# A change to a kernel

A Trainium2 kernel in raw Bass. Each change is traced through the code before it is run; then its result is given, and at the end why.

## The inputs

From the reference program:

~~~python
D_MODEL = 1024
BATCH = 1
SEQ = 1024
DEPTH = 1
CHUNK = 64
EPS = 1e-6
D_MIX = D_MODEL
CONV_K = 4
SSD_HEADS = 8
SSD_HEAD_DIM = 64
SSD_DIM = SSD_HEADS * SSD_HEAD_DIM
SSD_GROUPS = 2
SSD_STATE = 128
SSD_CONV_DIM = SSD_DIM + 2 * SSD_GROUPS * SSD_STATE
ATT_HEADS = 4
ATT_KV_HEADS = 2
ATT_HEAD_DIM = 64
ATT_DIM = ATT_HEADS * ATT_HEAD_DIM
ATT_KV_DIM = ATT_KV_HEADS * ATT_HEAD_DIM
WINDOW = 128
WIN_CHUNKS = WINDOW // CHUNK
GDN_HEADS = 4
GDN_HEAD_K = 64
GDN_HEAD_V = 64
GDN_KDIM = GDN_HEADS * GDN_HEAD_K
GDN_DIM = GDN_HEADS * GDN_HEAD_V
GDN_CONV_DIM = 2 * GDN_KDIM + GDN_DIM
FF = ((8 * D_MODEL // 3 + 255) // 256) * 256
IN_SIZES = (ATT_DIM, ATT_KV_DIM, ATT_KV_DIM,
            SSD_DIM, SSD_CONV_DIM, SSD_HEADS,
            GDN_CONV_DIM, GDN_DIM, GDN_HEADS, GDN_HEADS)
IN_COLS = sum(IN_SIZES)
GRID_W = 64
HEAD_DIM = 64
N_Q_HEADS = 8
N_KV_HEADS = 2
GQA_GROUP = N_Q_HEADS // N_KV_HEADS
ATTN_WIDTH = N_Q_HEADS * HEAD_DIM
Q_BLOCK = 128
CHUNK_2 = 128
def setup_inputs(seed=0):
    out = dict(first_inputs(seed))
    for name, value in second_inputs(seed + 1).items():
        if name != "x":
            out[name + "_2"] = value
    return out
def setup_inputs(seed=0):
    import zlib
    import numpy as np
    out = dict(_drawn_inputs(seed))
    spreads = {}
    factors = {'attn_sinks': 64.0,
     'ssd_conv_b': 5.304,
     'gdn_dt_bias': 33.688,
     'gdn_norm_w': 3.557,
     'norm_gain_2': 3.81,
     'q_gain_2': 8.0,
     'k_gain_2': 8.0,
     'ln_v_gain_2': 8.0,
     'ln_v_bias_2': 33.575,
     'b_spatial_2': 8.0,
     'b_merge_2': 8.0,
     'gdn_A_log': 8.0}
    for name, (base, spread) in spreads.items():
        noise = np.random.default_rng([zlib.crc32(name.encode()), seed]).standard_normal(out[name].shape)
        drawn = base * np.exp(spread * noise) if base else spread * noise
        out[name] = __import__('jax').numpy.asarray(drawn.astype(out[name].dtype))
    for name, factor in factors.items():
        out[name] = (out[name] * factor).astype(out[name].dtype)
    return out
~~~

## The kernel

This version passes the check below. Parts that the changes do not touch are left out, as marked.

~~~python
from contextlib import ExitStack
from itertools import islice
import numpy as np
import concourse.bass as bass
from concourse import mybir
F32 = mybir.dt.float32
F32R = mybir.dt.float32r
BF16 = mybir.dt.bfloat16
I32 = mybir.dt.int32
ALU = mybir.AluOpType
ACT = mybir.ActivationFunctionType
AX = mybir.AxisListType.X
P = 128
T = 1024
NT = T // P
D = 1024
KD = D // P
# ... lines 18 to 24 left out
O2_Q, O2_K, O2_V, O2_GA, O2_U, O2_VI, O2_GB, O2_M = 0, 512, 640, 768, 1280, 1792, 2304, 2816
# ... lines 26 to 49 left out
def weight_units():
    ws, units = [], []
    def add(name, kt, row, pieces, kinds):
        ws.append((name, kt, row, pieces))
        for s, kind in enumerate(kinds):
            units.append(dict(w=len(ws) - 1, kt=kt, sub=s, kind=kind))
# ... lines 56 to 75 left out
    def gate(f):
# ... lines 77 to 84 left out
    for _, _, _, _, parts, _ in DOWN:
        for p in PAIRS:
            ws.append(("ffn_w_down", None, p, parts))
# ... lines 88 to 108 stand in the diff
DOWN = (
    ("M4", [(1, 1)], None, SUB, [(1, 0), (0, 0)], [(0, 0, None), (1, 0, None)]),
# ... lines 111 to 133 left out
def schedule(units):
    by = {u["kind"]: n for n, u in enumerate(units)}
# ... lines 136 to 139 left out
    def run(kinds, after=lambda kd: []):
        for kd in kinds:
            if kd not in begun:
                s.append(("unit", by[kd]))
            s.extend([x for d, x in late if d <= 0])
            late[:] = [(d - 1, x) for d, x in late if d > 0] + list(after(kd))
# ... lines 146 to 170 left out
    def at(kind, c, lv=None):
# ... lines 172 to 212 left out
    for m in range(pairs):
        nxt = m + 1 < pairs
        s += [("a2x", (m, 2))] + [("a2v", (m, 0)), ("a2x", (m, 3))] + exps(2 * m + 4) + [("a2v", (m, 1))] + scores(2 * m + 5)
        s += [("a2x", (m + 1, 0))] * nxt + [("a2v", (m, 2))] + [("a2x", (m + 1, 1))] * nxt
# ... lines 217 to 237 stand in the diff
    s += tk("wo2", (1, 2, 1), (1, 3, 1)) + [("final", 1)]
    return s
def products_of(item):
    kind, a = item
    made = {"sa": ["bc0", "bc1"], "rk": ["kT", "qT"], "rj": ["kq0", "kq1"]}
    if kind in made:
# ... lines 244 to 253 left out
def build_program(nc, a, out):
    ws, units = weight_units()
    unit_of = {u["kind"]: n for n, u in enumerate(units)}
# ... lines 257 to 262 left out
    for it in sched:
# ... lines 264 to 267 left out
    for it in sched:
        kind, j = it
# ... lines 270 to 300 left out
        before = sorted({bank_last[b] for b in range(b0, b0 + width) if b in bank_last})
# ... lines 302 to 308 left out
    for x, it in enumerate(sched):
        kind, j = it
        if kind in ("unit", "half"):
# ... lines 312 to 322 left out
    for it in sched:
        kind, j = it
        if kind in ("unit", "half", "tk"):
# ... lines 326 to 347 left out
        jobs.append(dict(key=key, slot=s0, user=user, freed=[jobs[x]["user"] for x in freed]))
# ... lines 349 to 361 left out
    for it in sched:
# ... lines 363 to 394 left out
    for it in sched:
# ... lines 396 to 401 left out
    z_dram = nc.dram_tensor("z_spill", [T, 768], F32).ap()
    x1_dram = nc.dram_tensor("x1_spill", [T, D], F32).ap()
# ... lines 404 to 409 stand in the diff
        def sem(name):
            return ctx.enter_context(nc.semaphore(name))
        def sbuf(name, shape, kb, dt=F32):
            return nc.alloc_sbuf_tensor_at(name, [P] + list(shape), dt, offset=SBUF_BASE + int(kb * 1024), align_bytes=8)
        hT = [sbuf("h_hi", [KD, T], 0, F32R), sbuf("h_lo", [KD, T], 32, F32R)]
# ... lines 415 to 427 left out
        cols = sbuf("cols", [112], 106)
# ... lines 429 to 451 left out
        av = sbuf("av", [1 + NT, P], 189)
# ... lines 453 to 459 left out
        cacc = [sbuf(f"cacc{i}", [T], 200.5 + 4 * i) for i in range(2)]
        zst = sbuf("zst", [2, 4, P], 208.5)
        sm = [sbuf(f"sm{i}", [NT, 16], 212.5 + 0.5 * i) for i in range(6)]
# ... lines 463 to 519 left out
        bsum = [m1, m4, m3, ca]
# ... lines 521 to 525 left out
        aoT = sbuf("aoT", [4, T], 108)
# ... lines 527 to 529 left out
        st2 = [sbuf(f"st2_{i}", [T], 180 + 4 * i) for i in range(2)]
        st2q = [sbuf(f"st2q_{i}", [T], 108 + 4 * i) for i in range(2)]
# ... lines 532 to 537 left out
        qkg = sbuf("qkg", [2, 64], 216.5)
        Pb = [sbuf(f"Pb{i}", [T], 180 + 4 * i) for i in range(4)]
# ... lines 540 to 560 stand in the diff
        fgb = sbuf("fgb", [D], 172)
        G = [ctx.enter_context(nc.psum_tensor(f"gemm{i}", [P, T], F32)) for i in range(2)]
        S = [ctx.enter_context(nc.psum_tensor(f"side{i}", [P, 512], F32)) for i in range(4)]
        con_loaded, rest_loaded, small_loaded = sem("con_loaded"), sem("rest_loaded"), sem("small_loaded")
        x_loaded = [sem(f"x_loaded{i}") for i in range(NT)]
        raw_loaded = [sem(f"raw_loaded{i}") for i in range(4)]
        w_split = sem("w_split")
        pool_hi = sem("pool_hi")
        gemm_done = [sem(f"gemm_done{i}") for i in range(4)]
        gemm_read = [sem(f"gemm_read{i}") for i in range(4)]
        side_done = [sem(f"side_done{i}") for i in range(4)]
        side_read = [sem(f"side_read{i}") for i in range(4)]
        act_step, dve_step = sem("act_step"), sem("dve_step")
        N = {k: sem(k) for k in (
            "init_done", "ss_ready", "diag_ready", "hi_ready", "conv_acc", "conv_act", "sm_abs", "sm_exp", "inv_done", "x_exp",
            "sm_arg", "beta_ready", "da_ready", "eacs_ready", "prep_done", "att_max", "att_exp", "rec_kb",
            "rec_vn", "rec_S", "mix_ssd", "mix_gdn", "gated", "sq_gdn", "kbv_ready", "resid_done", "d_hi", "d_low", "d_sum", "d_used", "d_copied", "w_sum_v", "rope_done", "gb_used",
# ... lines 578 to 589 stand in the diff
                             "out_stored"))
        def gemm_bank(n):
            b0, end = gemm_use[n][:2]
            return G[b0 // 2][:] if end > b0 else G[b0 // 2][:, b0 % 2 * 512:b0 % 2 * 512 + 512]
        def unit_done(eng, n):
            kd = units[n]["kind"] if not isinstance(n, tuple) else (None,)
            if isinstance(n, tuple) and n[0] == "dm":
                _, i, x = n
# ... lines 598 to 643 left out
        def gemm_product(eng, n):
            eng.wait_ge(gemm_done[gemm_use[n][1]], gemm_use[n][2])
        def gemm_consumed(eng, n):
            eng.wait_ge(gemm_read[gemm_use[n][1]], gemm_use[n][2])
# ... lines 648 to 663 left out
        def mul_weight(j):
            if j[0] == "dm":
                w = job_raw(j)[0]
                op = DOWN[j[1]][3]
                return raw_quarter(w, 0), None if op is None else raw_quarter(w, 1), op
            w = units[j[0]]["w"]
# ... lines 670 to 677 stand in the diff
            return [hT[x][:, r, t] for x in range(2)]
        def comb_of(q, k):
            b11, b12, b21, b22 = (hfull[:, k + 4 * i, 512 * t:512 * t + 512] for i in range(2) for t in range(2))
            x, y, op = [(b11, b22, ALU.add), (b21, b11, ALU.subtract), (b12, b22, ALU.subtract), (b21, b22, ALU.add), (b11, b12, ALU.add)][q]
# ... lines 682 to 686 left out
        def comb_low(eng, q, k):
            eng.wait_ge(N["comb_hi"], 4 * (1, 0, 2, 3, 4).index(q) + k + 1)
            _, _, _, x, dst = comb_of(q, k)
# ... lines 690 to 695 stand in the diff
        def weight_sum(eng, ops, step, who, n, begun):
            if n not in sum_of or sum_of[n]["who"] != who or n in begun:
# ... lines 698 to 706 left out
        def weight_low(eng, ops, who, n):
# ... lines 708 to 712 left out
            ops.tensor_tensor(quarter(wlo, slot), x, quarter(whi, slot), ALU.subtract).then_inc(w_split, 1)
# ... lines 714 to 720 left out
        def side_consumed(eng, key):
            p = prod[key]
            eng.wait_ge(side_read[p % 4], p // 4 + 1)
        class Steps:
# ... lines 725 to 731 left out
            def frees(self, ins, key):
                p = prod[key]
                ins.then_inc(side_read[p % 4], 1)
                self.eng.wait_ge(side_read[p % 4], p // 4 + 1)
# ... lines 736 to 740 left out
            def frees_gemm(self, ins, n):
                ins.then_inc(gemm_read[gemm_use[n][1]], 1)
                self.eng.wait_ge(gemm_read[gemm_use[n][1]], gemm_use[n][2])
# ... lines 744 to 746 left out
        def hslice(c):
            return slice(c * P, (c + 1) * P)
# ... lines 749 to 754 left out
        def mix_gain(k):
            c = None if k < 2 else 102 + k if k < 6 else 108
            return None if c is None else cols[:, c:c + 1]
        def over(ap, m):
# ... lines 759 to 765 stand in the diff
            if r is not None and (r, 0) in prod:
                p = prod[r, 1 if (r, 1) in prod else 0]
                eng.wait_ge(side_done[p % 4], p // 4 + 1)
        tok_items = {"convT", "zT", "avT", "viT", "q2T"}
# ... lines 770 to 796 left out
        def _(sp):
            def load_weights(w):
                name, kt, row, pieces = ws[w]
                if w >= 4:
                    sp.wait_ge(w_split, raw_free[w - 4])
                if kt is None:
                    for q, (m, n) in enumerate(pieces):
                        src = a[name][(2 * row + m) * P:(2 * row + m + 1) * P, 512 * n:512 * n + 512]
                        sp.dma_start(raw[w % 4][:, 512 * q:512 * q + 512], src).then_inc(raw_loaded[w % 4], 16)
                    return
                src = a[name].rearrange("(k p) n -> p k n", p=P)
                dst = raw[w % 4][:].rearrange("p (k n) -> p k n", k=kt)
                o = 0
                for c0, width in pieces:
                    sp.dma_start(dst[:, :, o:o + width], src[:, row:row + kt, c0:c0 + width]).then_inc(raw_loaded[w % 4], 16)
                    o += width
            def load_z(c):
                if c >= 2:
                    sp.wait_ge(N["gated"], c - 1)
                else:
                    sp.wait_ge(z_out[0], 16 * 6)
# ... lines 818 to 849 left out
            for w in range(2, len(ws)):
                if w == rec_weight:
# ... lines 852 to 866 left out
                    for i in range(2):
                        src = x_blocks[i].rearrange("(g b) (i n) -> (b i) g n", b=4, i=32)
                        dst = qkv[:, :, P * i:P * i + P].rearrange("p c (h n) -> p c h n", h=4)
# ... lines 870 to 873 left out
                if w in (down0 + 5, down0 + 12):
                    part = int(w == down0 + 12)
                    if part == 0:
                        sp.wait_ge(f_out, 16 * len(spilled))
                    gemm_product(sp, (last_up, 6 if part else 4))
                    for key, n in sorted(spilled.items(), key=lambda x: x[1]):
                        if n // 8 == part:
                            sp.dma_start(f_at[key][:], f_dram[n]).then_inc(f_in[part], 16)
                load_weights(w)
            sp.wait_ge(out_stored, 16 * NT)
        @block.gpsimd
        def _(pool):
            step = Steps(pool, N["pool_step"])
            gp = nc.gpsimd
            begun = set()
            split_hi = [0]
            def split(n):
# ... lines 891 to 904 left out
                hi, lo = whi[slot // 2], wlo[slot // 2]
                gp.tensor_scalar(hi[:], raw[key % 4][:], 1.0, 0.0, ALU.mult, ALU.add).then_inc(pool_hi, 1)
                split_hi[0] += 1
                pool.wait_ge(pool_hi, split_hi[0])
                gp.tensor_tensor(lo[:], raw[key % 4][:], hi[:], ALU.subtract).then_inc(w_split, 1)
# ... lines 910 to 912 left out
            for it in sched:
# ... lines 914 to 922 left out
                elif kind == "dsq" and j != (1, 1):
                    t, h = j
                    pool.wait_ge(gain_loaded, 32)
                    for pair in range(2):
# ... lines 927 to 932 stand in the diff
                        side_consumed(pool, (it, k))
                        step(gp.tensor_tensor(hT[1][:, k, t], hfull[:, k, t], hT[0][:, k, t], ALU.subtract), "low_ready")
# ... lines 935 to 981 left out
        def _(pe):
# ... lines 983 to 990 left out
            def unit(n, halves=(0, 1)):
# ... lines 992 to 1000 left out
                hi = whi[slot // 2][:].rearrange("p (k n) -> p k n", k=kt)
                lo = wlo[slot // 2][:].rearrange("p (k n) -> p k n", k=kt)
# ... lines 1003 to 1016 left out
            def down(i, x):
# ... lines 1018 to 1024 left out
                for c in range(4):
# ... lines 1026 to 1031 left out
                    for y in blocks:
                        f = ring[(ND * i + y) % 4]
                        slot = jobs[job_of["dm", i, y]]["slot"]
                        hi, lo = quarter(whi, slot), quarter(wlo, slot)
# ... lines 1036 to 1044 left out
            def tokens(name, h, j, hf):
# ... lines 1046 to 1049 left out
                hi, lo = (x[slot // 2][:].rearrange("p (k n) -> p k n", k=2) for x in (whi, wlo))
                if h == 0:
# ... lines 1052 to 1054 left out
                    else:
                        pe.wait_ge(N["yT_lo"], 2 * j + 2)
# ... lines 1057 to 1074 left out
            def mul(j):
# ... lines 1076 to 1078 left out
                hi, lo = (quarter(x, slot).rearrange("p (k n) -> p k n", k=4) for x in (whi, wlo))
                o = gemm_bank(j)
# ... lines 1081 to 1087 stand in the diff
                last.then_inc(gemm_done[gemm_use[j][1]], 1)
            def transposed(it, blocks):
# ... lines 1090 to 1374 left out
        def _(act):
# ... lines 1376 to 1382 left out
            def z_store(it, hf):
                j = it[1]
                dst = z_dram[hf * 512:hf * 512 + 512, hslice(j)].rearrange("(c p) n -> p c n", p=P)
                act.dma_start(dst, zst[:, hf]).then_inc(z_out[hf], 16)
# ... lines 1387 to 1391 left out
            def unit(n):
# ... lines 1393 to 1420 left out
                elif kind == "ak":
                    gemm_product(act, n)
                    step(af(akT[0:64, 0, P:], g[0:64, :], ACT.Copy))
                    step.frees_gemm(af(akT[64:P, 1, P:], g[64:P, :], ACT.Copy), n)
                elif kind == "gate":
                    gemm_product(act, n)
# ... lines 1427 to 1445 stand in the diff
                    unit_done(act, u)
# ... lines 1447 to 1455 left out
            def block_hi(n):
# ... lines 1457 to 1464 left out
                x, y, _ = down_blocks(n)
# ... lines 1466 to 1478 left out
            def mul(j):
                n, i = j
                kind, before = units[n]["kind"][0], mul_before[0]
# ... lines 1482 to 1488 stand in the diff
                        x = units[n]["kind"][1] // 2, m, int(t.start > 0)
# ... lines 1490 to 1492 left out
                if i in (0, 1, 3):
                    if before is not None:
# ... lines 1495 to 1500 stand in the diff
                        step.frees_gemm(af(dst, gemm_bank(j), ACT.Copy), j)
                    else:
                        step(af(dst, gemm_bank(j), ACT.Copy), "t_copied")
# ... lines 1504 to 1514 left out
            for it in sched:
# ... lines 1516 to 1526 left out
                elif kind == "comb":
# ... lines 1528 to 1531 left out
                    for k in range(4):
                        if j in (2, 4):
                            act.wait_ge(N["comb_add"], 4 * (j == 4) + k + 1)
                        else:
                            act.wait_ge(N["comb_sum"], 4 * (1, 0, 3).index(j) + k + 1)
                        _, _, _, x, dst = comb_of(j, k)
# ... lines 1538 to 1586 left out
                elif kind == "mx":
                    for k in range(KD):
                        b = side_product(act, (it, k))
                        dst = hT[0][:, k, j * 512:j * 512 + 512]
# ... lines 1591 to 1691 left out
                elif kind == "load":
# ... lines 1693 to 1702 left out
                    elif j in (8, 9):
                        r = j - 8
                        act.wait_ge(N["d_sum"], block_sums.index(ND * (3, 5)[r] + ND - 1) + 1)
# ... lines 1706 to 1724 left out
                    elif j == 3:
                        side_consumed(act, (("a2t", NT - 1), 0))
                        side_product(act, (("a2v", (NT * 4 - 1, 0)), 0))
                        act.dma_start(wsr[:], a["w_spatial_2"].rearrange("g i j -> i g j")).then_inc(ln_loaded, 16)
                        src = a["b_spatial_2"]
                        for h in range(2):
                            act.dma_start(bsp[64 * h:64 * h + 64], bass.AP(src.tensor, src.offset + h * P, [[0, 64], [2 * P, 4], [1, P]])).then_inc(ln_loaded, 16)
                        for i, name in enumerate(("ln_v_gain_2", "ln_v_bias_2")):
                            src = a[name]
                            act.dma_start(lnp[:, i, :], bass.AP(src.tensor, src.offset, [[0, P], [1, 512]])).then_inc(ln_loaded, 16)
# ... lines 1735 to 1740 stand in the diff
                elif kind == "q2B":
                    if j == 4:
                        act.wait_ge(x2_out[0], 16)
                        act.wait_ge(x2_out[1], 16)
                    for n in range(4):
                        t = slice(n % 2 * 512, n % 2 * 512 + 512)
                        b = side_product(act, (it, n))
                        dst = qp[:, 2 * j + n // 2, t] if j < 4 else kp[:, n // 2, 0, t]
                        step(af(dst, b[:], ACT.Copy), "hi_ready")
                elif kind == "v2T":
                    for h in range(2):
                        b = side_product(act, (it, h))
                        dst = vp[:, 4 * h:4 * h + 4].rearrange("p c k (s d) -> p c k s d", s=2)[:, :, :, 0, :]
# ... lines 1754 to 1774 left out
                elif kind == "a2v" and j[1] == 3:
                    key = ("a2v", (j[0], 0)), 0
                    if j[0] >= 2:
                        side_product(act, (("a2o", j[0] - 2), 0))
# ... lines 1779 to 1792 stand in the diff
                        if c % 2 == 0:
# ... lines 1794 to 1801 left out
        def _(dve):
# ... lines 1803 to 1819 left out
            def low(dst, b, hi, key=None, gain=None):
                hi_count[0] += 1
                dve.wait_ge(N["hi_ready"], hi_count[0])
                if gain is None:
                    ins = v.tensor_tensor(dst, b, hi, ALU.subtract)
                else:
                    ins = v.scalar_tensor_tensor(out=dst, in0=b, scalar=gain, in1=hi, op0=ALU.mult, op1=ALU.subtract)
# ... lines 1827 to 1831 left out
            def residual(r, c):
                src, dst = (mo, acc)[r][:, c, :], norm_row(r + 1, c)
# ... lines 1834 to 1840 left out
            def unit(n):
# ... lines 1842 to 1851 left out
                elif kind == "up":
                    gemm_consumed(dve, unit_of["gate", j])
# ... lines 1854 to 1879 stand in the diff
                before = 4 * pairs_before(n)
                def add(dst, x, op, last):
                    ins = v.tensor_tensor(dst, x, b, op)
                    if last:
                        step.frees_gemm(ins, j)
                    else:
                        step(ins)
# ... lines 1887 to 1892 stand in the diff
                        add(sg[m][:, t], x, ALU.add, True)
                        return
                    add(dst, x, ALU.add, True)
                    dve.wait_ge(N["sg_ready"], before + (2, 4, 5, 6).index(i) + 1)
                    x = p, m, int(t.start > 0)
                    f = sg[m][:, t] if x in spilled else f_at[x][:]
# ... lines 1899 to 1904 stand in the diff
                    dve.wait_ge(N["t_copied"], copies[0])
                if i == 1:
                    gemm_consumed(dve, (n, 0))
# ... lines 1908 to 1942 left out
            def block_low(n):
# ... lines 1944 to 1946 left out
                x, y, _ = down_blocks(n)
# ... lines 1948 to 1950 left out
            def down_evict(i, c):
# ... lines 1952 to 1960 left out
                for t, h, op in adds:
                    x = acc[:, 4 * t + c, 512 * h:512 * h + 512]
                    ins = v.tensor_tensor(x, x, b, op)
# ... lines 1964 to 1974 left out
            for it in sched:
# ... lines 1976 to 2003 left out
                elif kind == "csum" and j in (0, 1, 3):
                    for k in range(4):
                        comb_source(dve, j, k)
                        x, y, op, dst, _ = comb_of(j, k)
# ... lines 2008 to 2023 left out
                elif kind == "tk":
                    name, h, x, hf = j
                    part = slice(512 * h, 512 * h + 512)
                    for c in range(4 * hf, 4 * hf + 4) if x == 3 else ():
# ... lines 2028 to 2032 left out
                        else:
                            if (h, c) == (0, 0):
                                dve.wait_ge(x2_in, 32)
                            ins = v.tensor_tensor(ob[:, c, part], b, x2[:, c, part], ALU.add)
# ... lines 2037 to 2158 left out
                elif kind == "ao":
                    b = side_product(dve, (it, 0))
                    for p in range(2):
                        o = atts[:, j, :].rearrange("p (k q d) -> p q k d", k=2, q=2)[:, p]
                        s = b[:, 0:256].rearrange("p (k q d) -> p q k d", k=2, q=2)[:, p]
                        ins = v.tensor_tensor(o, s, widen(aden[:, 2 * p:2 * p + 2], 64), ALU.mult)
# ... lines 2165 to 2315 left out
                elif kind == "a2o":
# ... lines 2317 to 2321 left out
                    step.frees(v.tensor_tensor(h64(ot[:, h * 64:h * 64 + P]), b[:, 0:256].rearrange("p (h n) -> p h n", h=2)[:, :, 0:64],
                                               widen(a2r[:], 64), ALU.mult), (it, 0))
# ... lines 2324 to 2344 stand in the diff
                    row_norms(j, "rs_ready")
# ... lines 2346 to 2365 left out
~~~

## The check

Each version is built for the chip and then run in the instruction-level simulator with its race detector on. The run must end, and the outputs must be finite and agree with the reference within bounds. A version can fail by a data race, a semaphore race, a deadlock, NaN or inf, wrong values, a read of memory that it has not written, or a refusal by the build. The simulator fills memory that was never written with NaN and refuses most reads of bytes that still belong to an earlier tile. The race detector takes semaphore waits and drains, with what follows from them, as order. Queue order serves between TensorE's matmuls and transposes, except in the row-tile case below; on another engine it does not order a compute instruction's write after an earlier compute instruction's read, whatever the distance. It also counts as data races, when nothing orders them, two engines on one PSUM bank and 32-partition quadrant, reads included; two matmuls from different row tiles of one tiling mode into one bank and quadrant; and two Pool instructions in which different Q7 cores both read or both write the same 16 partitions, the cores being counted from each operand's start partition. A wait on an engine's compute instruction covers its earlier compute instructions. Most reads of SBUF or PSUM bytes last written under another tensor's name are refused, padding included.

## Change 1, to the kernel above

~~~diff
--- before.py
+++ after.py
@@ -88,21 +88,24 @@
     add("w_in_2", 8, 0, [(O2_K, 128)], [("q2", 4)])
     for j in range(4):
         add("w_in_2", 8, 0, [(O2_Q + 128 * j, 128)], [("q2", j)])
-    add("w_in_2", 8, 0, [(O2_V, 128)], [("v2", 0)])
-    add("w_in_2", 8, 0, [(O2_GA, 128)], [("ga", 0)])
-    for o, kind in ((O2_VI, "vi"), (O2_GA, "ga"), (O2_U, "u2"), (O2_GB, "gb")):
-        for j in range(kind == "ga", 4):
-            add("w_in_2", 8, 0, [(o + 128 * j, 128)], [(kind, j)])
+    def second(kind, j):
+        o = {"v2": O2_V, "ga": O2_GA, "vi": O2_VI, "u2": O2_U, "gb": O2_GB, "sga": O2_M, "sgb": O2_M + 1024}[kind]
+        add("w_in_2", 8, 0, [(o + 128 * j, 128)], [(kind, j)])
+    for kind, j in [("v2", 0), ("ga", 0)] + [("vi", j) for j in range(4)] + [("ga", 1), ("u2", 0), ("u2", 1)]:
+        second(kind, j)
+    for kind, j in MERGED:
+        second(kind, j)
+        second(kind, j + 1)
     for j in range(0, 8, 2):
-        for s in range(2):
-            add("w_in_2", 8, 0, [(O2_M + 128 * (j + s), 128)], [("sga", j + s)])
-        for s in range(2):
-            add("w_in_2", 8, 0, [(O2_M + 1024 + 128 * (j + s), 128)], [("sgb", j + s)])
         add("w_proj_attn_2", 4, 0, [(128 * j, 256)], [("ya", j), ("ya", j + 1)])
         add("w_proj_gmlp_2", 4, 0, [(128 * j, 256)], [("yb", j), ("yb", j + 1)])
     token_major("w_out_2", "wo2")
     return ws, units
 NORMED = (3, 6, 7)
+MERGED = [("u2", 2), ("gb", 0), ("gb", 2), ("ga", 2)] + [(kind, j) for j in (6, 4, 2, 0) for kind in ("sga", "sgb")]
+SIGS = [m for m in MERGED if m[0] in ("sga", "sgb")]
+STORED = 5
+RELOADS = (("sga", 2, 3), ("sga", 4, 0), ("sgb", 4, 1), ("sga", 6, 3), ("sgb", 6, 2))
 EXTRA = {("wo", (1, 2)): 4, ("wo", (1, 3)): 6}
 MUL = (0, 3, 1, 2, 4, 6, 5)
 ADD, SUB = ALU.add, ALU.subtract
@@ -217,21 +220,26 @@
         s += [("a2v", (m, 3))] + exps(2 * m + 5) + scores(2 * m + 6)
         s += [("a2t", m // 4 - 1)] * (m % 4 == 0 and m > 0) + [("a2o", m)]
     s += [("a2t", NT - 1), ("load", 3)]
-    run([("vi", j) for j in range(4)], lambda kd: [(0, ("viT", kd[1]))])
+    for j in range(4):
+        run([("vi", j)], lambda kd: [(0, ("viT", kd[1]))])
+        s += [("c2", j)] * (j < 3)
     run([("ga", 1)], lambda kd: [(0, ("ln", 0))])
-    run([("ga", 2), ("ga", 3)])
-    run([("u2", j) for j in range(4)])
-    run([("gb", 0)], lambda kd: [(0, ("sp", c)) for c in range(4)])
-    run([("gb", 1)], lambda kd: [(0, ("sp", c)) for c in range(4, 8)])
-    run([("gb", 2), ("gb", 3)])
-    s.append(("split4", 0))
+    run([("u2", 0), ("u2", 1)])
+    s += [("sp", 0), ("sp", 1), ("c3", 0), ("sp", 2), ("sp", 3), ("sp", 4), ("c3", 1), ("sp", 5), ("sp", 6), ("sp", 7)]
+    for kd in MERGED:
+        for i in range(7):
+            s += [("mul", (by[kd], i))]
+            if kd == MERGED[-1]:
+                s += [("split4", 0)] * (i == 2) + [("split4", 1)] * (i == 4)
+    s.append(("sig", 0))
     for j in range(0, 8, 2):
-        run([("sga", j), ("sga", j + 1), ("sgb", j), ("sgb", j + 1)])
-        s += [("splity", k) for k in range(6 * (j == 6))]
         run([("ya", j), ("ya", j + 1)])
+        s += [("sig", 1)] * (j == 0) + [("sig", 3)] * (j == 2)
         for x in (j, j + 1):
             run([("yb", x)])
-            s += [("splity", x)] * (j == 6)
+            s += [("splity", x - 1)] * (x > 0)
+        s += [("sig", 2)] * (j == 0) + [("sig", 4)] * (j == 2)
+    s.append(("splity", 7))
     s.append(("load", 4))
     s += tk("wo2", *((h, x, hf) for h, x, hf in ((0, 0, 0), (0, 0, 1), (0, 1, 0), (0, 1, 1), (0, 2, 0), (0, 2, 1), (0, 3, 0), (0, 3, 1))))
     s += tk("wo2", (1, 0, 0), (1, 0, 1), (1, 1, 0), (1, 1, 1), (1, 2, 0), (1, 3, 0)) + [("final", 0)]
@@ -404,6 +412,7 @@
     x2_dram = nc.dram_tensor("x2_spill", [T, D], F32).ap()
     a_blocks = nc.dram_tensor("a_blocks", [NT, 4, 4, 32, 32], F32).ap()
     f_dram = nc.dram_tensor("f_spill", [16, P, 512], F32).ap()
+    sig_dram = nc.dram_tensor("sig_spill", [STORED, P, 2 * T], F32).ap()
     x_blocks = nc.dram_tensor("x_blocks", [2, P, 1024], F32).ap()
     ctx = ExitStack()
     with ctx:
@@ -540,21 +549,25 @@
         PT = [[sbuf(f"PT{i}_{k}", [512], 196 + 4 * i + 2 * k, F32R) for k in range(2)] for i in range(4)]
         ot = sbuf("ot", [512], 212)
         ovt = [sbuf(f"ovt{i}", [256], 214 + i) for i in range(2)]
-        uT = sbuf("uT", [4, T], 124)
-        vv = sbuf("vv", [NT, 512], 140)
-        gaT = sbuf("gaT", [3, T], 156)
+        cmb2 = [[sbuf(f"cmbs{q}_{i}", [4, 512], 124 + 16 * q + 8 * i, F32R) for i in range(2)] for q in range(3)]
+        hF = [x[:].bitcast(F32) for x in hT]
+        vist = [sbuf(f"vist{i}", [T], 188 + 4 * i) for i in range(2)]
+        wt = [sbuf("wt0", [512], 210), sbuf("wt1", [512], 220)]
+        vv = sbuf("vv", [NT, 512], 172)
+        vm = vv[:].rearrange("p c (i n) -> p c i n", i=4)
+        uT = sbuf("uT", [4, T], 188)
         gaT0 = sbuf("gaT0", [T], 218.75)
-        wsr = sbuf("wsr", [8, P], 188)
-        wsT = sbuf("wsT", [8, P], 192)
-        bsp = sbuf("bsp", [4, P], 196)
-        lnp = sbuf("lnp", [2, 512], 198)
-        lsq = sbuf("lsq", [512], 202)
-        gbt = sbuf("gbt", [T], 204)
-        spt = sbuf("spt", [4, P], 208)
-        atT = [sbuf("at_hi", [4, T], 140, F32R), sbuf("at_lo", [4, T], 156, F32R)]
-        gmT = [sbuf("gm_hi", [4, T], 172, F32R), sbuf("gm_lo", [4, T], 188, F32R)]
-        yT = sbuf("yT", [KD, T], 108)
-        sig = [[sbuf(f"sig{i}{k}", [T], 204 + 4 * (2 * i + k)) for k in range(2)] for i in range(2)]
+        gaT1 = sbuf("gaT1", [T], 212)
+        wsr = sbuf("wsr", [8, P], 196)
+        lnp = sbuf("lnp", [2, 512], 200)
+        wsT = sbuf("wsT", [8, P], 204)
+        bsp = sbuf("bsp", [4, P], 208)
+        lsq = sbuf("lsq", [512], 220)
+        quads = [sbuf(f"quad{i}", [2, T], (204, 172, 180, 212)[i]) for i in range(4)]
+        quad_of = {kd: (n - 1) % 3 for n, kd in enumerate(MERGED) if n > 0}
+        atT = [sbuf("at_hi", [4, T], 124, F32R), sbuf("at_lo", [4, T], 108, F32R)]
+        gmT = [sbuf("gm_hi", [4, T], 140, F32R), sbuf("gm_lo", [4, T], 188, F32R)]
+        yt = [sbuf(f"yt{i}", [T], 156 + 4 * i) for i in range(4)]
         ob = sbuf("ob", [NT, D], 108)
         x2 = sbuf("x2", [NT, D], 140)
         sqf = sbuf("sqf", [512], 204)
@@ -578,12 +591,15 @@
             "mean_done", "ln_done", "a2_max", "split_hi", "split_lo", "y_done", "yT_hi", "yT_lo", "final_done",
             "ga_gated", "pt_used", "fold_ready", "tok_sq", "kx_ready", "ed_ready", "o_summed", "sq_ssd",
             "ssd_rs", "gdn_rs", "pool_step", "sq_part", "rs_ready",
+            "c2_w", "c2_s", "c2_hi", "c2_lo", "c3_w", "c3_s", "c3_hi", "c3_lo", "quad_ready", "vm_used",
             "low_ready", "acc_gained", "comb_sum", "comb_add", "comb_hi", "comb_lo", "w_sum", "w_quarter_hi", "t_copied", "sg_ready", "f_made", "tok_used", "ob_sq", "ob_gained")}
         z_out = [sem(f"z_out{i}") for i in range(2)]
         z_in = [sem(f"z_in{i}") for i in range(2)]
         zg_in, a_out, a_in, x_out, x_in = (sem(x) for x in ("zg_in", "a_out", "a_in", "x_out", "x_in"))
         f_out, f_in = sem("f_out"), [sem(f"f_in{i}") for i in range(2)]
         x2_out = [sem(f"x2_out{i}") for i in range(2)]
+        sig_out = [sem(f"sig_out{i}") for i in range(STORED)]
+        sig_in = [sem(f"sig_in{i}") for i in range(len(RELOADS))]
         x1_out, x1_in = sem("x1_out"), [sem(f"x1_in{i}") for i in range(2)]
         res_loaded, gain_loaded, rope_loaded, ln_loaded, x2_in, out_stored = (
             sem(x) for x in ("res_loaded", "gain_loaded", "rope_loaded", "ln_loaded", "x2_in",
@@ -670,8 +686,13 @@
             a11, a12, a21, a22 = (raw_quarter(w + m, k) for m in range(2) for k in range(2))
             return [(a11, a22, ALU.add), (a21, a22, ALU.add), (a11, None, None), (a22, None, None), (a11, a12, ALU.add),
                     (a21, a11, ALU.subtract), (a12, a22, ALU.subtract)][MUL[j[1]]]
-        def mul_operand(i, k):
+        def mul_operand(i, k, second=False):
             p, lo, hi = MUL[i], slice(0, 512), slice(512, 1024)
+            if second and p in (0, 3, 2):
+                return [cmb2[(0, 3, 2).index(p)][x][:, k, :] for x in range(2)]
+            if second and p in (5, 6):
+                r, t = {5: (k, hi), 6: (4 + k, lo)}[p]
+                return [hT[1][:, r, t], hT[0][:, r, t]]
             if p in (0, 3, 2):
                 return [cmb[(0, 3, 2).index(p)][x][:, k, :] for x in range(2)]
             r, t = {1: (k, lo), 4: (4 + k, hi), 5: (k, hi), 6: (4 + k, lo)}[p]
@@ -690,6 +711,30 @@
             return eng.tensor_tensor(dst[1], x, dst[0], ALU.subtract)
         def raw_ready(eng, w):
             eng.wait_ge(raw_loaded[w % 4], 16 * sum(len(ws[x][3]) for x in range(w % 4, w + 1, 4)))
+        first_merged, last_merged = unit_of[MERGED[0]], unit_of[MERGED[-1]]
+        def pair_of(kd, k):
+            b11, b12, b21, b22 = ((k + 4 * i, slice(512 * t, 512 * t + 512)) for i in range(2) for t in range(2))
+            return [(b11, b22, ALU.add), (b21, b11, ALU.subtract), (b12, b22, ALU.subtract), (b21, b22, ALU.add), (b12, b11, ALU.add)][kd]
+        def merged_place(n, i):
+            m, t = mul_part((n, i))
+            kind, j = units[n]["kind"]
+            return uT[:, j + m, t] if kind == "u2" else quads[quad_of[kind, j]][:, m, t]
+        def merged_ready(eng, n, i):
+            eng.wait_ge(N["quad_ready"], 4 * MERGED.index(units[n]["kind"]) + (2, 4, 5, 6).index(i) + 1)
+        def stored_at(kind, j):
+            x = SIGS.index((kind, j - j % 2))
+            return x if x < STORED else None
+        def sig_place(kind, j):
+            for k, j0, q in RELOADS:
+                if (k, j0) == (kind, j - j % 2):
+                    return quads[q][:, j % 2, :]
+            return quads[quad_of[kind, j - j % 2]][:, j % 2, :]
+        def sig_ready(eng, kind, j):
+            for x, (k, j0, q) in enumerate(RELOADS):
+                if (k, j0) == (kind, j - j % 2):
+                    eng.wait_ge(sig_in[x], 16)
+                    return
+            merged_ready(eng, unit_of[kind, j - j % 2], 6)
         def mul_part(j):
             m, t = {2: (1, 0), 4: (0, 1), 5: (0, 0), 6: (1, 1)}[j[1]]
             return m, slice(512 * t, 512 * t + 512)
@@ -759,7 +804,7 @@
             return ap.unsqueeze(1).to_broadcast([P, m, ap.shape[1]])
         def stage_of(kd):
             m = stage_uses[kd][0]
-            bufs = {"conv": cacc, "sm": cacc, "z": cacc, "av": cacc, "q2": st2q, "v2": st2q}.get(kd[0], st2)
+            bufs = {"conv": cacc, "sm": cacc, "z": cacc, "av": cacc, "q2": st2q, "v2": st2q}.get(kd[0], vist)
             return m, bufs[m % 2]
         def stage_free(eng, m):
             r = stage_reader.get(m - 2)
@@ -927,6 +972,22 @@
                         pool.wait_ge(N["sq_part"], 16 + 8 * t + 4 * h + 2 * pair + 2)
                         x = acc[:, 4 * t + 2 * pair:4 * t + 2 * pair + 2, 512 * h:512 * h + 512]
                         step(gp.tensor_tensor(x, x, over(gbc2[:, 512 * h:512 * h + 512], 2), ALU.mult), "acc_gained")
+                elif kind == "c2":
+                    if j == 0:
+                        side_consumed(pool, (("a2t", NT - 1), 0))
+                        pool.wait_ge(N["ga_gated"], 1)
+                    for k in range(4):
+                        (r1, t1), (r2, t2), op = pair_of(j, k)
+                        if 4 * j + k >= 2:
+                            pool.wait_ge(N["c2_s"], 4 * j + k - 1)
+                        step(gp.tensor_tensor(wt[k % 2][:], hF[1][:, r1, t1], hF[1][:, r2, t2], op), "c2_w")
+                elif kind == "c3":
+                    gemm_product(pool, unit_of["u2", 1])
+                    for k in range(4):
+                        (r1, t1), (r2, t2), op = pair_of(3 + j, k)
+                        if 4 * j + k >= 2:
+                            pool.wait_ge(N["c3_s"], 4 * j + k - 1)
+                        step(gp.tensor_tensor(wt[k % 2][:], hF[1][:, r1, t1], hF[1][:, r2, t2], op), "c3_w")
                 elif kind == "norm" and j[0] == 1:
                     t = slice(512 * j[1], 512 * j[1] + 512)
                     for k in range(KD):
@@ -1081,7 +1142,11 @@
                 for k in range(4):
                     if j[0] == unit_of["gate", 2] and MUL[j[1]] not in (1, 4):
                         pe.wait_ge(N["comb_lo"], {3: 1, 0: 5, 2: 9, 6: 13, 5: 17}[MUL[j[1]]] + k)
-                    b = mul_operand(j[1], k)
+                    if j[0] == first_merged and MUL[j[1]] in (0, 3, 2):
+                        pe.wait_ge(N["c2_lo"], {0: 1, 3: 5, 2: 9}[MUL[j[1]]] + k)
+                    if j[0] == first_merged and MUL[j[1]] in (6, 5):
+                        pe.wait_ge(N["c3_lo"], {6: 1, 5: 5}[MUL[j[1]]] + k)
+                    b = mul_operand(j[1], k, units[j[0]]["kind"] in MERGED)
                     mm(o, hi[:, k, :], b[0], start=k == 0, stop=False)
                     mm(o, hi[:, k, :], b[1], start=False, stop=False)
                     last = mm(o, lo[:, k, :], b[0], start=False, stop=k == 3)
@@ -1427,19 +1492,8 @@
                     step.frees_gemm(af(sg[j % 2][:], g[:], ACT.Silu), n)
                 elif kind in ("ga", "u2"):
                     gemm_product(act, n)
-                    dst = uT[:, j, :] if kind == "u2" else gaT[:, j - 1, :] if j else gaT0[:]
+                    dst = uT[:, j, :] if kind == "u2" else gaT1[:] if j else gaT0[:]
                     step.frees_gemm(af(dst, g[:], ACT.Silu if kind == "ga" else ACT.Gelu_apprx_tanh), n)
-                elif kind == "gb":
-                    gemm_product(act, n)
-                    if j > 0:
-                        act.wait_ge(N["gb_used"], j)
-                    step.frees_gemm(af(gbt[:], g[:], ACT.Silu), n)
-                elif kind in ("sga", "sgb"):
-                    gemm_product(act, n)
-                    i = 0 if kind == "sga" else 1
-                    if j >= 2:
-                        act.wait_ge(N["y_done"], j - 1)
-                    step.frees_gemm(af(sig[i][j % 2][:], g[:], ACT.Sigmoid, bias=cols[:, 88 + 8 * i + j:89 + 8 * i + j]), n)
             def hi_of_quarter(n):
                 key, slot = jobs[n]["key"], jobs[n]["slot"]
                 for u in jobs[n]["freed"]:
@@ -1482,7 +1536,19 @@
                 def final(i):
                     m, t = mul_part((n, i))
                     count = 4 * pairs_before(n) + (2, 4, 5, 6).index(i) + 1
-                    if kind == "gate":
+                    if units[n]["kind"] in MERGED:
+                        j = units[n]["kind"][1]
+                        x = merged_place(n, i)
+                        gemm_consumed(act, (n, i))
+                        if kind in ("sga", "sgb"):
+                            c = 88 + 8 * (kind == "sgb") + j + m
+                            step(af(x, x, ACT.Sigmoid, bias=cols[:, c:c + 1]), "quad_ready")
+                            if i == 6 and stored_at(kind, j) is not None:
+                                y = stored_at(kind, j)
+                                act.dma_start(sig_dram[y], quads[quad_of[kind, j]][:].rearrange("p m n -> p (m n)")).then_inc(sig_out[y], 16)
+                        else:
+                            step(af(x, x, ACT.Gelu_apprx_tanh if kind == "u2" else ACT.Silu), "quad_ready")
+                    elif kind == "gate":
                         gemm_consumed(act, (n, i))
                         step(af(sg[m][:, t], sg[m][:, t], ACT.Silu), "sg_ready")
                     else:
@@ -1495,6 +1561,8 @@
                         gemm_consumed(act, (before, 4 if i == 3 else 2))
                     else:
                         act.wait_ge(N["comb_lo"], 12)
+                    if n == first_merged:
+                        act.wait_ge(N["c2_lo"], 12)
                     gemm_product(act, j)
                     dst = {0: m1, 1: m4, 3: m3}[i][:]
                     if i == 0:
@@ -1735,6 +1803,7 @@
                     elif j == 4:
                         gemm_consumed(act, unit_of["yb", 7])
                         gemm_consumed(act, unit_of["yb", 6])
+                        act.wait_ge(N["yT_lo"], 8)
                         act.dma_start(x2[:], x2_dram.rearrange("(c p) n -> p c n", p=P)).then_inc(x2_in, 16)
                         src = a["final_gain_2"]
                         act.dma_start(fgb[:], bass.AP(src.tensor, src.offset, [[0, P], [1, D]])).then_inc(x2_in, 16)
@@ -1779,14 +1848,41 @@
                     b = side_product(act, key)
                     step.frees(af(ovt[j[0] % 2][:], b[:, 0:256], ACT.Copy), key)
                 elif kind == "split4":
-                    act.wait_ge(N["ga_gated"], 4)
-                    act.wait_ge(N["gb_used"], 4)
-                    for k in range(8):
-                        step(af((atT if k < 4 else gmT)[0][:, k % 4, :], (aoT if k < 4 else uT)[:, k % 4, :], ACT.Copy), "split_hi")
+                    if j == 0:
+                        gemm_product(act, (last_merged, 0))
+                        act.wait_ge(N["ga_gated"], 6)
+                    else:
+                        gemm_product(act, (last_merged, 1))
+                        act.wait_ge(N["gb_used"], 8)
+                    for k in range(4):
+                        step(af((gmT if j else atT)[0][:, k, :], (uT if j else aoT)[:, k, :], ACT.Copy), "split_hi")
                 elif kind == "splity":
-                    gemm_product(act, unit_of["sgb", 7])
+                    if j == 0:
+                        gemm_product(act, (last_merged, 6))
                     act.wait_ge(N["y_done"], j + 1)
-                    step(af(hT[0][:, j, :], yT[:, j, :], ACT.Copy), "yT_hi")
+                    step(af(hT[0][:, j, :], yt[j % 4][:], ACT.Copy), "yT_hi")
+                elif kind == "c2":
+                    if j == 0:
+                        side_consumed(act, (("a2t", NT - 1), 0))
+                    for k in range(4):
+                        act.wait_ge(N["c2_s"], 4 * j + k + 1)
+                        step(af(cmb2[j][0][:, k, :], bsum[k][:], ACT.Copy), "c2_hi")
+                elif kind == "c3":
+                    for k in range(4):
+                        (r1, t1), _, _ = pair_of(3 + j, k)
+                        act.wait_ge(N["c3_s"], 4 * j + k + 1)
+                        step(af(hT[1][:, r1, t1], bsum[k][:], ACT.Copy), "c3_hi")
+                elif kind == "sig":
+                    k, j0, q = RELOADS[j]
+                    y = stored_at(k, j0)
+                    if j == 0:
+                        gemm_consumed(act, (last_merged, 6))
+                    elif j in (1, 3):
+                        gemm_consumed(act, unit_of["ya", 1 if j == 1 else 3])
+                    else:
+                        act.wait_ge(N["y_done"], 2 if j == 2 else 4)
+                    act.wait_ge(sig_out[y], 16)
+                    act.dma_start(quads[q][:].rearrange("p m n -> p (m n)"), sig_dram[y]).then_inc(sig_in[j], 16)
                 elif kind == "final":
                     act.wait_ge(N["rs_ready"], j + 1)
                     for c in range(4 * j, 4 * j + 4):
@@ -1854,26 +1950,54 @@
                     gemm_product(dve, n)
                     dve.wait_ge(x1_out, 32)
                     step.frees_gemm(v.tensor_tensor(f0[:, j, :], sg[j][:], g[:], ALU.mult), n)
-                elif kind == "ga" and j > 0:
-                    if j == 1:
-                        gemm_consumed(dve, unit_of["ga", 0])
-                        step(v.tensor_tensor(aoT[:, 0, :], aoT[:, 0, :], gaT0[:], ALU.mult), "ga_gated")
+                elif kind == "ga" and j == 1:
                     gemm_consumed(dve, n)
-                    step(v.tensor_tensor(aoT[:, j, :], aoT[:, j, :], gaT[:, j - 1, :], ALU.mult), "ga_gated")
-                elif kind == "gb":
-                    gemm_consumed(dve, n)
-                    gemm_consumed(dve, unit_of["u2", j])
-                    step(v.tensor_tensor(uT[:, j, :], uT[:, j, :], gbt[:], ALU.mult), "gb_used")
+                    step(v.tensor_tensor(aoT[:, 1, :], aoT[:, 1, :], gaT1[:], ALU.mult), "ga_gated")
                 elif kind == "ya":
-                    gemm_consumed(dve, unit_of["sga", j])
+                    sig_ready(dve, "sga", j)
                     gemm_product(dve, n)
-                    step.frees_gemm(v.tensor_tensor(yT[:, j, :], sig[0][j % 2][:], g[:], ALU.mult), n)
+                    if j >= 4:
+                        dve.wait_ge(N["yT_hi"], j - 3)
+                    step.frees_gemm(v.tensor_tensor(yt[j % 4][:], sig_place("sga", j), g[:], ALU.mult), n)
                 elif kind == "yb":
-                    gemm_consumed(dve, unit_of["sgb", j])
+                    sig_ready(dve, "sgb", j)
                     gemm_product(dve, n)
-                    step.frees_gemm(v.tensor_tensor(sig[1][j % 2][:], sig[1][j % 2][:], g[:], ALU.mult), n)
-                    step(v.tensor_tensor(yT[:, j, :], yT[:, j, :], sig[1][j % 2][:], ALU.add), "y_done")
+                    x = sig_place("sgb", j)
+                    step.frees_gemm(v.tensor_tensor(x, x, g[:], ALU.mult), n)
+                    step(v.tensor_tensor(yt[j % 4][:], yt[j % 4][:], x, ALU.add), "y_done")
             copies = [0]
+            def gated_by(n, i):
+                kind, j = units[n]["kind"]
+                m, t = mul_part((n, i))
+                merged_ready(dve, n, i)
+                dst = (aoT if kind == "ga" else uT)[:, j + m, t]
+                step(v.tensor_tensor(dst, dst, merged_place(n, i), ALU.mult), "ga_gated" if kind == "ga" else "gb_used")
+            def mixed(q, t):
+                if q < 2:
+                    gemm_consumed(dve, unit_of["u2", q])
+                else:
+                    merged_ready(dve, unit_of["u2", 2], 6)
+                x = uT[:, q, 512 * t:512 * t + 512].rearrange("p (c n) -> p c n", c=4)
+                step(v.tensor_tensor(x, x, vm[:, 4 * t:4 * t + 4, q, :], ALU.mult), "vm_used")
+            def gates(n, i):
+                x = MERGED.index(units[n]["kind"])
+                if x == 1:
+                    if i < 5:
+                        mixed(i - 1, 0)
+                        mixed(i - 1, 1)
+                    if i == 5:
+                        gated_by(n, 2)
+                    if i == 6:
+                        gated_by(n, 4)
+                elif x <= 4:
+                    if i == 1:
+                        gated_by(unit_of[MERGED[x - 1]], 5)
+                    if i == 2:
+                        gated_by(unit_of[MERGED[x - 1]], 6)
+                    if i == 4 and x < 4:
+                        gated_by(n, 2)
+                    if i == 6 and x < 4:
+                        gated_by(n, 4)
             def mul(j):
                 n, i = j
                 kind, b = units[n]["kind"][0], gemm_bank(j)
@@ -1887,6 +2011,13 @@
                 def final(dst, x):
                     m, t = mul_part(j)
                     p = units[n]["kind"][1] // 2
+                    if units[n]["kind"] in MERGED:
+                        if i == 2 and units[n]["kind"] in SIGS:
+                            y = SIGS.index(units[n]["kind"])
+                            if y >= 3:
+                                dve.wait_ge(sig_out[y - 3], 16)
+                        add(merged_place(n, i), x, ALU.add, True)
+                        return
                     if kind == "gate":
                         if i == 2 and spills_before(p):
                             dve.wait_ge(f_out, 16 * spills_before(p))
@@ -1899,6 +2030,8 @@
                     step(v.tensor_tensor(f, sg[m][:, t], dst, ALU.mult), "f_made")
                 if i == 0:
                     return
+                if units[n]["kind"] in MERGED[1:]:
+                    gates(n, i)
                 gemm_product(dve, j)
                 if i in (1, 3):
                     copies[0] += 1
@@ -2324,21 +2457,42 @@
                 elif kind == "a2t":
                     b = side_product(dve, (it, 0))
                     step.frees(v.tensor_copy(aoT[:, :, hslice(j)], b[:].rearrange("p (i n) -> p i n", i=4)), (it, 0))
+                elif kind == "load" and j == 3:
+                    gemm_consumed(dve, unit_of["ga", 0])
+                    step(v.tensor_tensor(aoT[:, 0, :], aoT[:, 0, :], gaT0[:], ALU.mult), "ga_gated")
+                elif kind == "c2":
+                    for k in range(5):
+                        if k < 4:
+                            (r1, t1), (r2, t2), op = pair_of(j, k)
+                            step(v.tensor_tensor(bsum[k][:], hF[0][:, r1, t1], hF[0][:, r2, t2], op))
+                            dve.wait_ge(N["c2_w"], 4 * j + k + 1)
+                            step(v.tensor_tensor(bsum[k][:], bsum[k][:], wt[k % 2][:], ALU.add), "c2_s")
+                        if k > 0:
+                            dve.wait_ge(N["c2_hi"], 4 * j + k)
+                            step(v.tensor_tensor(cmb2[j][1][:, k - 1, :], bsum[k - 1][:], cmb2[j][0][:, k - 1, :], ALU.subtract), "c2_lo")
+                elif kind == "c3":
+                    gemm_product(dve, unit_of["u2", 1])
+                    for k in range(5):
+                        if k < 4:
+                            (r1, t1), (r2, t2), op = pair_of(3 + j, k)
+                            step(v.tensor_tensor(bsum[k][:], hF[0][:, r1, t1], hF[0][:, r2, t2], op))
+                            dve.wait_ge(N["c3_w"], 4 * j + k + 1)
+                            step(v.tensor_tensor(bsum[k][:], bsum[k][:], wt[k % 2][:], ALU.add), "c3_s")
+                        if k > 0:
+                            (r1, t1), _, _ = pair_of(3 + j, k - 1)
+                            dve.wait_ge(N["c3_hi"], 4 * j + k)
+                            step(v.tensor_tensor(hT[0][:, r1, t1], bsum[k - 1][:], hT[1][:, r1, t1], ALU.subtract), "c3_lo")
                 elif kind == "sp":
-                    if j == 0:
-                        for q in range(4):
-                            gemm_consumed(dve, unit_of["u2", q])
                     b = side_product(dve, (it, 0))
-                    step.frees(v.tensor_tensor(spt[:], b[:].rearrange("p (i n) -> p i n", i=4), bsp[:], ALU.add), (it, 0))
-                    step(v.tensor_tensor(uT[:, :, hslice(j)], uT[:, :, hslice(j)], spt[:], ALU.mult))
+                    step.frees(v.tensor_tensor(vm[:, j], b[:].rearrange("p (i n) -> p i n", i=4), bsp[:], ALU.add), (it, 0))
                 elif kind == "split4":
-                    for k in range(8):
-                        dve.wait_ge(N["split_hi"], k + 1)
-                        d = atT if k < 4 else gmT
-                        step(v.tensor_tensor(d[1][:, k % 4, :], (aoT if k < 4 else uT)[:, k % 4, :], d[0][:, k % 4, :], ALU.subtract), "split_lo")
+                    for k in range(4):
+                        dve.wait_ge(N["split_hi"], 4 * j + k + 1)
+                        d = gmT if j else atT
+                        step(v.tensor_tensor(d[1][:, k, :], (uT if j else aoT)[:, k, :], d[0][:, k, :], ALU.subtract), "split_lo")
                 elif kind == "splity":
                     dve.wait_ge(N["yT_hi"], j + 1)
-                    step(v.tensor_tensor(hT[1][:, j, :], yT[:, j, :], hT[0][:, j, :], ALU.subtract), "yT_lo")
+                    step(v.tensor_tensor(hT[1][:, j, :], yt[j % 4][:], hT[0][:, j, :], ALU.subtract), "yT_lo")
                 elif kind == "final":
                     for c in range(4 * j, 4 * j + 4):
                         dve.wait_ge(N["ob_sq"], 8 + c + 1)
~~~

### Trace

**Step 1. Hunks in order.**
- - Weight list: the second block's `u2` 2 and 3, `gb`, `ga` 2 and 3, `sga`, `sgb` become pairs in `MERGED`, in a new order. `SIGS`, `STORED`, `RELOADS` are added.
- Schedule: adds `c2`, `c3`, merged `mul` items, `sig`; splits `split4`; interleaves `splity`.
- DRAM: `sig_dram`. SBUF: `cmb2` 124–172, `vist` 188–196, `wt` 210 and 220, `vv`/`vm` 172–188, `uT` 188–204, `gaT1` 212, `wsr` 196, `lnp` 200, `wsT` 204, `bsp` 208, `lsq` 220, `quads` 204/172/180/212, `atT`, `gmT`, `yt`.
- Semaphores: `c2_*`, `c3_*`, `quad_ready`, `vm_used`, `sig_out`, `sig_in`.
- Helpers: `mul_operand(second)`, `pair_of`, `merged_*`, `sig_*`; `stage_of` now uses `vist`.
- Pool, PE, Act and DVE get the bodies for these items; `load 4` gains a `yT_lo` wait.

**Step 2. Are the seven products right?** `MUL` = (0,3,1,2,4,6,5). `pair_of(0..2)` gives b11+b22, b21−b11, b12−b22 for products 0, 3, 2, matching `(0, 3, 2).index(p)`. `c3` 0 puts b21+b22 at (4+k, lo), and `c3` 1 puts b12+b11 at (k, hi), high part in `hT[1]`, low in `hT[0]`. `mul_operand` returns `[hT[1], hT[0]]` at those places. Products 1 and 4 read b11 and b22, which nothing overwrites. PE waits `c2_lo` 1/5/9+k and `c3_lo` 1/5+k, agreeing with production order.

**Step 3. May `c3` overwrite `hT`?** The last ordinary reader is `u2` 1. DVE waits `gemm_product(dve, unit_of["u2", 1])`; Act waits `c3_s`, which follows both DVE's read and Pool's `c3_w`. Both writes are ordered.

**Step 4. `wt` within `c2`.** Trip x = 4j+k writes `wt[x % 2]` and waits `c2_s` ≥ x−1, so trip x−2 has been read. First trips 0 and 1 wait only at entry: `ga_gated` ≥ 1 covers the read of `gaT0` (218.75–222.75), which `wt1` (220–222) overlaps. Last trip 11 waits for 10.

**Step 5. `wt` from `c2` to `c3`.** Trips 0 and 1 of `c3` have no `c2_s` wait. Are reads 10 and 11 ordered? Act's `c2` 2 waits `c2_s` ≥ 12 and precedes Act's `vi` 3, which stages `vist` for `viT` 3; PE does `viT` 3 before `u2` 1. `gemm_product(pool, unit_of["u2", 1])` therefore carries it.

**Step 6. `wt1` against `lsq`.** Both are [512] F32 at 220–222. The `run` helper appends a late item after the next unit, so the order is `ga` 1, `viT` 3, `u2` 0, `ln` 0, `u2` 1, `sp` 0, `sp` 1, `c3` 0. Pool's `c3` trip 1 has 4·0+1 < 2, so its only wait is the product of `u2` 1. Does that product imply that `ln` has finished with `lsq`? PE's `u2` 1 depends on its weights, on `hT`, and on its PSUM bank pair being released. If the pairs alternate, that release is Act's read of `ga` 1, before `ln`. DVE orders its own `c3` behind `sp`, but Pool does not wait for that until trip 2 (`c3_s` ≥ 1). The printed lines give no edge from `ln`'s use of `lsq` to this Pool write. The engine that touches `lsq` and Pool's look-ahead weight waits are left out; an incidental edge could come from there.

**Step 7. `bsum` after `c3`.** `bsum` is m1, m4, m3, ca, and `act.wait_ge(N["c2_lo"], 12)` does not name `c3`. Act itself waited `c3_s` 8 in `c3` 1. On DVE the low steps 0 and 1 precede that increment, so m1 and m4 are free. Low step 2 reads m3 after it, and Act writes m3 at i = 3. If Act runs `final(2)` before that copy, `gemm_consumed(act, (n, 2))` orders it; the call's place is left out. This is a second opening, less sure than step 6.

**Step 8. `vm` and `mixed`.** `sp` j writes `vm[:, j]` over chunk j after the side product. `mixed` at `gb` 0, i = 1..4 covers q = 0..3; q ≥ 2 waits `merged_ready(u2 2, 6)`. Quad 1 and quad 2, over `vv`, are first written in later units by the same engine, whose `step` waits.

**Step 9. Gates.** `ga_gated` counts 1 + 1 + 4 = 6; `gb_used` counts 4 + 4 = 8. Both agree with the `split4` waits. `gated_by(prev, 5)` and `(prev, 6)` fall at i = 1 and 2 of the next unit, before `split4`.

**Step 10. Quads and the spill.** `quad_of` gives sga6→0, sgb6→1, sga4→2, sgb4→0, sga2→1, sgb2→2, sga0→0, sgb0→1. At i = 2, y ≥ 3 waits `sig_out[y - 3]`, which is precisely the previous tenant. Reloads: sga2→3 after the last merged product, sga4→0 after `ya` 1, sgb4→1 after `y_done` 2, sga6→3 after `ya` 3, sgb6→2 after `y_done` 4. Each names the former tenant's last reader, and each semaphore is waited at its full 16, as the Trainium skill's DMA page demands.

**Step 11. Late overlays.** `atT` low lies exactly on `aoT`, `gmT` low on `uT`; each subtraction reads and writes the same place. `atT` high over `cmb2[0]` waits product 0, `gmT` high over `cmb2[1]` waits product 3 (i = 1), and `yt` over `cmb2[2]` follows the `ya` product. `yt[j % 4]` reuse waits `yT_hi` j−3, and DVE's `splity` j−4 precedes `ya` j. `x2` over `yt` waits `yT_lo` 8.

**Step 12. Operands and progress.** The Pool additions read and write only SBUF; the Trainium skill's PSUM page bars GpSimd from PSUM and none occurs. `uT` over `vist` is held by PE finishing `viT` 3 before `u2` 0. Over `wsr` and `lnp`, DVE writes it only after every `sp`. No waiting cycle shows among `c2`, `c3`, `sp` and the units.

**Step 13. Weighing.** Arithmetic, counts, quads and reloads hold. What stays open is Pool's second `c3` write into `wt1` while `ln` may still use `lsq` in the same bytes, with m3 behind it. The forecast is a data race at `wt1`/`lsq`, held moderately because `ln`'s body is not printed.

Verdict before the run: it fails with a data race (chance of passing: 45 in 100).

### Result

The version failed with a data race.

~~~text
RaceCondition: Single-core race (core 0)
WRITE(m3_241) without proper synchronization with prior op READ(m3_241) which is DVE instruction #1767, but this WRITE is only synchronized with DVE instructions through #1766.
Prior Instruction I-25240 : DVE TensorTensor wait:S[c3_hi]>=7 out=[dt.float32r@h_hi_49_set+2560:[[8192, 128], [1, 512]]] in=[dt.float32@m3_241_set:[[512, 128], [1, 512]], dt.float32r@h_lo_50_set+2560:[[8192, 128], [1, 512]]] op=AluOpType.subtract  update:S[c3_lo]++1
Current Instruction I-19416 : ACT Activation wait:S[gemm_done0]>=48 out=[dt.float32@m3_241_set:[[512, 128], [1, 512]]] in=[dt.float32@gemm0_set:[[1024, 128], [1, 512]], 0, 1, 0] func=ActivationFunctionType.Copy  update:S[t_copied]++1
~~~

## Trying a fix

Step 7 found this. DVE #1767 waits `c3_hi` 7, so it is the low step of `c3` 1 on `bsum[2]`, m3; Act's i = 3 copy is ordered only through #1766. Act must wait for `c3_lo`, whose count 8 also covers `c2_lo` 12 and every `bsum` read.

~~~diff
--- before.py
+++ after.py
@@ -1563,5 +1563,5 @@
                         act.wait_ge(N["comb_lo"], 12)
                     if n == first_merged:
-                        act.wait_ge(N["c2_lo"], 12)
+                        act.wait_ge(N["c3_lo"], 8)
                     gemm_product(act, j)
                     dst = {0: m1, 1: m4, 3: m3}[i][:]
~~~

`c3_lo` reaches 8 after DVE's last read of m1, m4, m3 and `ca`, so all three copies of the first merged unit are covered. Both `c3` items precede that unit in the schedule and need none of its products, so no cycle should arise. The `wt1` write of step 6 comes before the reported copy and drew no message. The remaining risk is a later fault, in the quads, reloads or overlays, that the early stop hid. Chance of passing: 73 in 100.

The patched version passed the check.

The run confirms that the patch cures the fault: the check passes, and dropping `c2_lo` 12 loses no order, since DVE finishes `c2` before `c3`. The patched version was not run on a chip. The wait is slightly wider than needed. `m3` needs only count 7, and the i = 0 and 1 copies, already covered, now wait for 8 too, so their possible overlap with the last low steps is given up. No other printed place needs mending.

## Why change 1 failed

The deciding rule comes from the check: a write must be ordered after another engine's earlier read, by waits or drains and what follows from them, and a wait for the step that filled the scratch does not by itself cover a later read of it. PE's waits do not help: i = 3 is product 2, and PE waits `c3_lo` only for products 6 and 5, at i = 5 and 6.

In the kernel before the change, the same copy ran only for earlier `mul` items, behind `comb_lo` 12 or `gemm_consumed` of the preceding unit, and no `c3` used `m3`.

The Trainium skill's architecture page calls unsynchronised access a real hazard, but whether ACT would arrive early enough on a chip was not tested.

The trace in hindsight. The forecast of a data race was right, but its leading cause was wrong: step 13 says "a data race at `wt1`/`lsq`", while the reported race is the one that step 7 had reached.

Step 7 decided it: `c2_lo` 12 "does not name `c3`". It left one escape, `final(2)` running first with its `gemm_consumed`, in lines left out; the message shows that no such edge covers the read. Its ranking, "less sure than step 6", was false.

Step 6 rested on left-out lines (what touches `lsq`, Pool's weight waits). The patched version keeps `wt1`, `lsq` and Pool's waits unchanged and passes, so the checker finds no race there; the printed lines do not show which edge orders it.

To carry over. When a new stage borrows scratch that a later engine overwrites, check that the overwrite is ordered, directly or through other waits, after the last read of those bytes (here `c3_lo` 7). A count that marks the scratch filled (`c3_s`) covers only the reads issued before it, as it did for m1 and m4, and an earlier stage's count (`c2_lo`) covers none of the new stage's reads.
